# A change to a kernel

A Trainium2 kernel in Tile. Each change is traced through the code before it is run; then its result is given, and at the end why.

## The inputs

From the reference program:

~~~python
D_MODEL = 1024
BATCH = 1
SEQ = 512
DEPTH = 2
GRID_W = 64
CHUNK = 128
EPS = 1e-6
MIX_WIDTH = D_MODEL
RET_HEADS = 8
RET_DH = (MIX_WIDTH // 2) // RET_HEADS
RET_WIDTH = RET_HEADS * RET_DH
ROPE_BASE = 10000.0
NA_HEADS = 8
NA_DH = (MIX_WIDTH // 2) // NA_HEADS
NA_WIDTH = NA_HEADS * NA_DH
NA_WIN_R = 8
NA_WIN_C = 16
NA_QBLK = 16
AB_IN_DIM = 4 * RET_WIDTH + 3 * NA_WIDTH
SSD_INNER = 2 * D_MODEL
SSD_HEADDIM = 64
SSD_HEADS = SSD_INNER // SSD_HEADDIM
SSD_GROUPS = 4
SSD_HPG = SSD_HEADS // SSD_GROUPS
SSD_STATE = 128
SSD_CONV = 5
SSD_XBC = SSD_INNER + 2 * SSD_GROUPS * SSD_STATE
SSD_IN_DIM = SSD_INNER + SSD_XBC + 2 * SSD_HEADS
FFN_DIM = 2816
FFN_CONV = 3
N_EVEN = (DEPTH + 1) // 2
N_ODD = DEPTH // 2
CHUNK_2 = 64
N_MIXERS = 4
N_A = len(range(0, DEPTH, N_MIXERS))
N_B = len(range(1, DEPTH, N_MIXERS))
N_C = len(range(2, DEPTH, N_MIXERS))
N_D = len(range(3, DEPTH, N_MIXERS))
Q_BLOCK = 128
MLA_HEADS = 16
MLA_NOPE = 64
MLA_ROPE = 32
MLA_V = 64
def setup_inputs(seed=0):
    out = dict(first_inputs(seed))
    for name, value in second_inputs(seed + 1).items():
        if name != "x":
            out[name + "_2"] = value
    return out
def setup_inputs(seed=0):
    import zlib
    import numpy as np
    out = dict(_drawn_inputs(seed))
    spreads = {}
    factors = {'c_conv_b': 2.952,
     'norm_mix_2': 6.07,
     'norm_ffn_2': 3.682,
     'mla_q_norm_2': 8.0,
     'mla_kv_norm_2': 8.0,
     'mla_q_gain_2': 8.0,
     'mla_k_gain_2': 8.0,
     'mlstm_head_norm_2': 8.0}
    for name, (base, spread) in spreads.items():
        noise = np.random.default_rng([zlib.crc32(name.encode()), seed]).standard_normal(out[name].shape)
        drawn = base * np.exp(spread * noise) if base else spread * noise
        out[name] = __import__('jax').numpy.asarray(drawn.astype(out[name].dtype))
    for name, factor in factors.items():
        out[name] = (out[name] * factor).astype(out[name].dtype)
    return out
~~~

## The kernel

This version passes the check below. Parts that the changes do not touch are left out, as marked.

~~~python
from collections import deque
from contextlib import ExitStack
import numpy as np
import concourse.bacc as bacc
import concourse.bass as bass
import concourse.tile as tile
from concourse import mybir
from concourse.bass_utils import run_bass_kernel_spmd
F32 = mybir.dt.float32
F32R = mybir.dt.float32r
BF16 = mybir.dt.bfloat16
I32 = mybir.dt.int32
# ... lines 13 to 17 left out
P = 128
S = 512
D = 1024
KB = D // P
FF = 2816
FB = FF // P
# ... lines 24 to 26 left out
SLOT = 516
NSLOT = 78
def _layout(items):
    at, off = {}, 0
    for name, width in items:
        at[name] = (off, off + width)
# ... lines 33 to 103 left out
def pack(i):
# ... lines 105 to 110 left out
    na = np.concatenate([2048 + 512 * j + 128 * p + np.arange(128) for p in range(4) for j in range(3)])
# ... lines 112 to 149 left out
    a["w_if"] = _packT(i["mlstm_w_if_2"][0], np.tile(np.arange(8), 16))
# ... lines 151 to 158 left out
    for n, g in enumerate(gs):
# ... lines 160 to 169 left out
    put("qn", _cols(i["mla_q_norm_2"][0]))
# ... lines 171 to 181 left out
def weave(main, fill, ratio=1.0):
    tm = tf = 0.0
    live = True
    for c in main:
        tm += c
        while live and tf < tm * ratio:
            try:
                tf += next(fill)
            except StopIteration:
                live = False
        yield c
    if live:
        yield from fill
def chain(*gens):
    for g in gens:
        yield from g
def drain(*gens):
# ... lines 199 to 204 stand in the diff
        nc = self.nc
        def pool(name, bufs, **k):
            return ctx.enter_context(tc.tile_pool(name=name, bufs=bufs, **k))
        self.cp = pool("c", 1)
        self.wp = pool("w", 3)
        self.sp = pool("s", 1)
        self.mp = pool("m", 3)
        self.pp = pool("pp", 1, space=PSUM)
        self.dp = pool("dr", 1, space=DRAM)
        self.slots = deque(range(NSLOT))
        self.banks = deque(range(8))
        self.own = {}
        self.n = 0
        self.low = NSLOT
        self.prm = self.cp.tile([P, NPRM], F32, name="prm")
        self.cst = self.cp.tile([P, NCST], F32, name="cst")
        self.ones = self.cp.tile([P, P], F32, name="ones")
        self.idb = self.cp.tile([P, P], BF16, name="idb")
        self.mlab = self.cp.tile([P, P], BF16, name="mlab")
        self.mupb = self.cp.tile([P, P], BF16, name="mupb")
        self.mlowb = self.cp.tile([P, P], BF16, name="mlowb")
        self.sel = self.cp.tile([P, 64], F32R, name="sel")
# ... lines 227 to 229 left out
        nc.vector.tensor_copy(self.idb, self.c("id"))
# ... lines 231 to 233 left out
        nc.vector.tensor_add(self.sel, self.c("id")[:, 0:64], self.c("id")[:, 64:128])
    def p(self, name):
        s, e = PRM[name]
        return self.prm[:, s:e]
# ... lines 238 to 240 left out
    def T(self, *shape, dt=F32):
        shape = shape or (S,)
        i = self.slots.popleft()
        self.low = min(self.low, len(self.slots))
        self.n += 1
        full = self.sp.tile([P, SLOT], dt, tag=f"S{i}", name=f"v{self.n}")
        w = int(np.prod(shape))
        t = full[:, :w]
        if len(shape) == 2:
            t = t.rearrange("p (a b) -> p a b", b=shape[1])
        elif len(shape) == 3:
            t = t.rearrange("p (a b c) -> p a b c", b=shape[1], c=shape[2])
        self.own[id(t)] = (i, t)
        return t
    def R(self, *shape):
        return self.T(*shape, dt=F32R)
    def rel(self, *ts):
        for t in ts:
            if isinstance(t, (list, tuple)):
                self.rel(*t)
            else:
                self.slots.append(self.own.pop(id(t))[0])
    def bank(self):
        i = self.banks.popleft()
        self.n += 1
        t = self.pp.tile([P, S], F32, tag=f"B{i}", name=f"b{self.n}")
        self.own[id(t)] = (i, t)
        return t
    def brel(self, *ts):
        for t in ts:
            self.banks.append(self.own.pop(id(t))[0])
    def sm(self, tag, *shape, bufs=None):
        w = int(np.prod(shape))
        t = self.mp.tile([P, w], F32, tag=tag, name=f"{tag}_{self.n}", bufs=bufs)
        self.n += 1
        if len(shape) == 2:
            t = t.rearrange("p (a b) -> p a b", b=shape[1])
# ... lines 278 to 286 stand in the diff
        else:
# ... lines 288 to 294 stand in the diff
        self.nc.gpsimd.tensor_add(out, x, y)
    def wload(self, src):
        nc = self.nc
        w = src.shape[-1]
        self.n += 1
        raw = self.wp.tile([P, 1024], F32, tag="raw", name=f"wr{self.n}")[:, :w]
        hi = self.wp.tile([P, 1024], F32R, tag="whi", name=f"wh{self.n}")[:, :w]
        lo = self.wp.tile([P, 1024], F32R, tag="wlo", name=f"wl{self.n}")[:, :w]
        nc.sync.dma_start(out=raw, in_=src)
        nc.scalar.activation(hi, raw, AF.Copy)
        self.sub(lo, raw, hi.bitcast(F32))
        return hi, lo
    def mm3(self, ps, lh, ll, rh, rl, start, stop):
        mm = self.nc.tensor.matmul
# ... lines 309 to 314 stand in the diff
            ps = self.bank()
            parts = -(-kb // 8)
            k0 = 0
            for c in range(parts):
                kn = (kb - k0 + parts - c - 1) // (parts - c)
                wh, wl = self.wload(w[n][:, k0 * P:(k0 + kn) * P])
                for k in range(kn):
                    s = slice(k * P, (k + 1) * P)
                    kk = k0 + k
                    self.mm3(ps, wh[:, s], wl[:, s], xh[kk], xl[kk], kk == 0, kk == kb - 1)
                k0 += kn
                if c < parts - 1:
                    yield 0.648 * kn
            evac(n, ps)
            self.brel(ps)
            yield 0.648 * kn
    def gemm_N(self, w, kper, nc_, kb, X, evac, before=None, keep=False):
        xh, xl = X
        ps = [self.bank() for _ in range(4)]
        for ch in range(kb // kper):
            wh, wl = self.wload(w[ch])
            for kk in range(kper):
# ... lines 337 to 339 left out
                s = slice(kk * nc_, (kk + 1) * nc_)
                for tb in range(4):
                    t = slice(tb * P, (tb + 1) * P)
                    self.mm3(ps[tb][:, :nc_], xh[k][:, t], xl[k][:, t], wh[:, s], wl[:, s], k == 0, k == kb - 1)
            if ch == kb // kper - 1:
                evac(ps)
# ... lines 346 to 359 stand in the diff
        shape = list(out.shape)[1:]
        w = int(np.prod(shape))
        v, t = self.sm(f"nv{w}", *shape, bufs=2), self.sm(f"nt{w}", *shape, bufs=2)
        nc.vector.tensor_scalar(out=v, in0=src, scalar1=scale, scalar2=EPS, op0=ALU.mult, op1=ALU.add)
        nc.vector.tensor_scalar(out=t.bitcast(I32), in0=v.bitcast(I32), scalar1=1, scalar2=None,
                                op0=ALU.logical_shift_right)
        nc.vector.tensor_scalar(out=out.bitcast(I32), in0=t.bitcast(I32), scalar1=-1, scalar2=0x5F3759DF,
                                op0=ALU.mult, op1=ALU.add)
        for _ in range(3):
# ... lines 369 to 383 stand in the diff
    def bcast_sb(self, col):
        b = self.bcast(col)
        t = self.T()
# ... lines 387 to 405 stand in the diff
        u, s, s2, q = t
        nc.vector.scalar_tensor_tensor(out=u, in0=v, scalar=-1.0, in1=v, op0=ALU.mult, op1=ALU.min)
        nc.scalar.activation(u, u, AF.Exp)
        nc.vector.tensor_scalar_add(s, u, 2.0)
# ... lines 410 to 413 left out
        for k in (15, 13, 11, 9, 7, 5, 3):
            nc.vector.scalar_tensor_tensor(out=q, in0=q, scalar=1.0 / k, in1=s2, op0=ALU.add, op1=ALU.mult)
        nc.vector.scalar_tensor_tensor(out=q, in0=q, scalar=1.0, in1=s, op0=ALU.add, op1=ALU.mult)
        nc.vector.tensor_scalar(out=s, in0=v, scalar1=0.0, scalar2=0.5, op0=ALU.max, op1=ALU.mult)
# ... lines 418 to 449 stand in the diff
            self.brel(b)
    def spill(self, x, name):
        d = self.dp.tile([KB, P, S], F32, name=name)
        for k in range(KB):
# ... lines 454 to 456 left out
    def reload(self, xd):
        x = []
        for k in range(KB):
            t = self.T()
# ... lines 461 to 488 stand in the diff
            X[0].append(h)
            X[1].append(l)
            self.square(sqs, x[k], k)
        return f
    def mixer0(self, x, xd):
        nc = self.nc
        X, sqs = ([], []), []
        cs0, rampl, rampr = self.T(NCS0), self.T(384), self.T(384)
        held = []
        drain(self.gemm_N(self.a["w_rq"], 2, 512, KB, X, held.extend, self.first_rows(x, "g0", X, sqs), keep=True))
# ... lines 499 to 501 left out
        rc = self.rcol(sqs, D, "rc0")
        self.rel(sqs, x)
        rb = self.bcast_sb(rc)
        rc8 = self.sm("rc08", 4, bufs=1)
        nc.vector.tensor_scalar_mul(rc8, rc, 0.125)
# ... lines 507 to 514 left out
        def rot(nm, r):
            def f(ps):
                out = []
                for tb in range(4):
                    t = self.T(8, 2, 32)
                    nc.scalar.activation(t, ps[tb], AF.Copy, scale=r[:, tb:tb + 1])
                    cb = cos[:, tb:tb + 1, :].to_broadcast([P, 16, 32])
                    sb = sin[:, tb:tb + 1, :].to_broadcast([P, 8, 32])
                    o, s1 = self.T(8, 2, 32), self.T(8, 2, 32)
                    nc.vector.tensor_mul(o.rearrange("p a b c -> p (a b) c"), t.rearrange("p a b c -> p (a b) c"), cb)
                    nc.vector.tensor_mul(s1[:, :, 0, :], t[:, :, 1, :], sb)
                    nc.vector.tensor_mul(s1[:, :, 1, :], t[:, :, 0, :], sb)
                    nc.vector.tensor_sub(o[:, :, 0, :], o[:, :, 0, :], s1[:, :, 0, :])
                    nc.vector.tensor_add(o[:, :, 1, :], o[:, :, 1, :], s1[:, :, 1, :])
                    self.rel(t, s1)
                    out.append(o)
                nat[nm] = out
            return f
        V = {}
        def vev(ps):
            for tb in range(4):
# ... lines 536 to 543 left out
                for hf in range(2):
                    hi, lo = self.R(2, 3, 64), self.R(2, 3, 64)
                    src = vc[:, 4 * hf:4 * hf + 4, :].rearrange("p (q b) c -> p q b c", b=2)
# ... lines 547 to 554 left out
        def ret_pair(p):
# ... lines 556 to 567 left out
            Y = self.bank()
            first = True
            for hh in range(2):
# ... lines 571 to 580 left out
                for lb in range(4):
# ... lines 582 to 591 left out
                    wh, wl = self.R(), self.R()
# ... lines 593 to 604 left out
            sq, ys = self.T(), self.T()
# ... lines 606 to 618 left out
                nc.tensor.matmul(b[:, tb * P:(tb + 1) * P], re[:, tb].rearrange("p a b -> p (a b)"), self.c("id"),
                                 start=True, stop=True)
# ... lines 621 to 637 left out
        na = {}
        def naev(n, ps):
            p, j = divmod(n, 3)
            if j < 2:
# ... lines 642 to 647 left out
                hi, lo = self.R(), self.R()
# ... lines 649 to 653 left out
            else:
# ... lines 655 to 661 left out
                for hf in range(2):
                    b = self.bank()
                    src = w[hf].rearrange("p a b c -> p (a b c)")
                    for j in range(4):
                        nc.tensor.transpose(b[:, j * P:(j + 1) * P], src[:, j * P:(j + 1) * P], self.c("id"))
# ... lines 667 to 670 left out
        def na_pair(p):
            (qh, ql), (kh, kl), vn = na[p, 0], na[p, 1], na[p, 2]
            Ob = self.bank()
            for hf in range(2):
                for hh in range(2):
# ... lines 676 to 699 left out
                    b = self.bank()
# ... lines 701 to 707 left out
                    for j in range(2):
                        cb = 2 * hf + j
                        for kk in range(2):
                            nc.tensor.matmul(Ob[o, cb * P:(cb + 1) * P], vn[hf][:, 2 * j + kk, o], pt[:, 2 * j + kk],
                                             start=hf == 0 and j == 0 and kk == 0, stop=hf == 1 and j == 1 and kk == 1)
                    self.rel(pt)
                    yield 3.0
            self.rel(qh, ql, kh, kl, vn)
            hi, lo = self.R(), self.R()
            src = Ob.rearrange("p (b r c) -> p r b c", b=4, c=16)
            v4 = lambda t: t.rearrange("p (r b c) -> p r b c", b=4, c=16)
            nc.scalar.activation(v4(hi), src, AF.Copy)
            nc.vector.tensor_sub(v4(lo), src, v4(hi.bitcast(F32)))
            self.brel(Ob)
            O[4 + p] = (hi, lo)
            yield 1.0
        def nag(p):
            yield from self.gemm_T(self.a["w_na"], 3 * p, 3 * p + 3, KB, X, naev)
        rot("rq", rc)(held)
        self.brel(*held)
        drain(self.gemm_N(self.a["w_rk"], 2, 512, KB, X, rot("rk", rc8)),
              self.gemm_N(self.a["w_rv"], 2, 512, KB, X, vev))
        drain(weave(chain(ret_pair(0), ret_pair(1), ret_pair(2), ret_pair(3)),
                    chain(nag(0), nag(1)), 0.55))
        self.rel(list(V.values()), nat["rq"], nat["rk"], cs0, rampl, rampr)
        drain(weave(chain(na_pair(0), na_pair(1)), chain(nag(2), nag(3)), 1.2))
        drain(weave(chain(na_pair(2), na_pair(3)), self.gemm_T(self.a["w_rg"], 0, 4, KB, X, rgev), 0.8))
# ... lines 735 to 747 stand in the diff
        us = {}
        H = ([], [])
        def ev(n, ps):
            h, u = self.T(), self.T()
            q = prm[:, n]
            nc.vector.tensor_mul(h, ps, rb)
            nc.scalar.activation(u, h, AF.Identity, scale=q[:, 1:2], bias=q[:, 3:4])
            nc.vector.scalar_tensor_tensor(out=u[:, 1:], in0=h[:, :S - 1], scalar=q[:, 0:1], in1=u[:, 1:],
                                           op0=ALU.mult, op1=ALU.add)
            nc.vector.scalar_tensor_tensor(out=u[:, :S - 1], in0=h[:, 1:], scalar=q[:, 2:3], in1=u[:, :S - 1],
                                           op0=ALU.mult, op1=ALU.add)
            self.rel(h)
            us[n % 2] = u
            if n % 2:
                ge = self.T()
                nc.scalar.activation(ge, us[0], AF.Gelu_apprx_tanh)
                nc.vector.tensor_mul(ge, ge, us[1])
                hi, lo = self.split(ge)
                H[0].append(hi)
# ... lines 767 to 783 stand in the diff
        nat = {n: self.T(4, 64) for n in ("sl", "ecs", "tw", "dec")}
        hl = self.R()
        def dtev(n, ps):
            t = self.T()
            nc.vector.tensor_mul(t, ps, rb)
            nc.scalar.activation(t, t, AF.Identity, bias=self.p("dtb"))
            b = self.bank()
            for tb in range(4):
                nc.tensor.transpose(b[:, tb * P:(tb + 1) * P], t[:, tb * P:(tb + 1) * P], self.c("id"))
# ... lines 793 to 801 left out
            nc.vector.scalar_tensor_tensor(out=la, in0=d3, scalar=-1.0, in1=ea.unsqueeze(1).to_broadcast([P, 4, 64]),
                                           op0=ALU.mult, op1=ALU.mult)
            b = self.bank()
# ... lines 805 to 822 left out
            b = self.bank()
            for c in range(4):
                nc.tensor.transpose(b[:, c * P:(c + 1) * P], c2[:, c].rearrange("p a b -> p (a b)"), self.c("id"))
# ... lines 826 to 830 left out
        def xev(n, ps):
# ... lines 832 to 860 left out
                nc.tensor.transpose(b[:, c * P:(c + 1) * P], src(c), self.c("id"))
            return b
        Y = {}
        def scan(g):
# ... lines 865 to 891 left out
            xs, hs, H = {}, {}, [None, None]
# ... lines 893 to 935 left out
            W = {}
# ... lines 937 to 953 left out
            sqs = []
            yb = {}
            def intra(i):
# ... lines 957 to 971 left out
                y, y2, sq = self.T(), self.T(), self.T()
# ... lines 973 to 978 left out
                nc.scalar.activation(sq, y2, AF.Square)
                Y[g, pr] = self.split(y2, self.p("cng")[:, n:n + 1])
                self.rel(y2)
                if pr in (1, 2):
                    self.pool_add(sqs[0], sqs[0], sq)
                    self.rel(sq)
                else:
                    sqs.append(sq)
            weigh(0, 0)
            weigh(1, 0)
            yield 2.0
            for n in range(3):
                for d in range(2):
# ... lines 992 to 994 left out
                    yield 3.0
# ... lines 996 to 999 left out
            yield 2.0
# ... lines 1001 to 1003 left out
            yield 2.0
            decay(1)
            yield 3.0
            for i in range(8):
                if i + 2 < 8:
                    decay(i + 2)
                yield 1.5
                intra(i)
                yield 2.5
            self.rel(cb, xn, inter)
            rg = self.rcol(sqs, 512, f"rg{g}")
            self.rel(sqs)
            Y[g, "r"] = self.bcast_sb(rg)
# ... lines 1017 to 1062 stand in the diff
            self.nc.vector.tensor_add(t, x[n], ps)
            self.rel(x[n])
            x[n] = t
        return f
    def mla(self, x):
# ... lines 1068 to 1074 stand in the diff
        cq, ckv = ([], []), ([], [])
        kr = self.T(4, 32)
        ssr = self.sm("ssr", 4, bufs=1)
        def lat(nm, dst, gain):
            def f(n, ps):
                t = self.T()
                nc.scalar.activation(t, ps, AF.Square)
                sq[nm].append(t)
                h, l = self.split(ps, self.p(gain)[:, n:n + 1])
                dst[0].append(h)
                dst[1].append(l)
            return f
# ... lines 1087 to 1089 left out
        def krev(n, ps):
            t = self.T()
            nc.vector.tensor_mul(t, ps, rb)
            b = self.bank()
            for tb in range(4):
                nc.tensor.transpose(b[:, tb * P:(tb + 1) * P], t[:, tb * P:(tb + 1) * P], self.c("id"))
            self.rel(t)
            u, w, v = self.T(4, 32), self.T(4, 32), self.T(4, 32)
            nc.scalar.activation(u, b.rearrange("p (t h) -> p t h", h=P)[:, :, 0:32], AF.Copy)
            self.brel(b)
            nc.scalar.activation(w, u, AF.Square)
            nc.vector.tensor_reduce(out=ssr, in_=w, op=ALU.add, axis=AX.X)
            nc.vector.tensor_mul(u, u, kg.unsqueeze(1).to_broadcast([P, 4, 32]))
            nc.vector.tensor_mul(w[:, :, 0:16], u[:, :, 0:16], cos)
            nc.vector.tensor_mul(w[:, :, 16:32], u[:, :, 16:32], cos)
            nc.vector.tensor_mul(v[:, :, 0:16], u[:, :, 16:32], sin)
            nc.vector.tensor_mul(v[:, :, 16:32], u[:, :, 0:16], sin)
            nc.vector.tensor_sub(kr[:, :, 0:16], w[:, :, 0:16], v[:, :, 0:16])
            nc.vector.tensor_add(kr[:, :, 16:32], w[:, :, 16:32], v[:, :, 16:32])
            self.rel(u, v, w)
# ... lines 1110 to 1117 stand in the diff
            b, v = self.colsum(sq[nm])
            self.rel(sq[nm])
            nc.vector.tensor_mul(r, v[:, :, 0], r2)
            self.brel(b)
            self.rsqrt(r, r, 1.0 / dim)
            nc.vector.tensor_mul(r, r, rc)
            nc.vector.tensor_mul(rr, r, r)
        self.rel(X, rb)
        qg = self.p("qgain")
        tabs = self.T(4, 4, 16)
        for n, (t, g) in enumerate(((cos, 0), (cos, 1), (self.c("nsin2").rearrange("p (t c) -> p t c", c=16), 1), (sin, 0))):
            nc.gpsimd.tensor_mul(tabs[:, :, n], t, qg[:, 16 * g:16 * g + 16].unsqueeze(1).to_broadcast([P, 4, 16]))
        Q = {}
        def nat(w, nc_, kb, C):
            W = [self.wload(w[:, k * nc_:min(kb, k + 2) * nc_]) for k in range(0, kb, 2)]
            for tb in range(4):
                ps = self.bank()
                t = slice(tb * P, (tb + 1) * P)
                for k in range(kb):
                    wh, wl = W[k // 2]
                    s = slice(k % 2 * nc_, (k % 2 + 1) * nc_)
                    self.mm3(ps[:, :nc_], C[0][k][:, t], C[1][k][:, t], wh[:, s], wl[:, s], k == 0, k == kb - 1)
                yield tb, ps
                self.brel(ps)
        def proj(qd):
            ss = self.sm("qss", 4, 4, bufs=2)
            Q[qd, "q"] = []
            for tb, ps in nat(self.a["w_uq"][qd], 384, 3, cq):
# ... lines 1146 to 1148 left out
                nc.scalar.activation(s, pv, AF.Square)
# ... lines 1150 to 1157 left out
                Q[qd, "q"].append(o)
# ... lines 1159 to 1167 left out
            for tb, ps in nat(self.a["w_ukv"][qd], 512, 2, ckv):
# ... lines 1169 to 1175 left out
                hi, lo = self.R(2, 3, 64), self.R(2, 3, 64)
                nc.gpsimd.memset(hi[:, :, 1, :].bitcast(F32), 0.0)
                nc.gpsimd.memset(lo[:, :, 1, :].bitcast(F32), 0.0)
                src = ps[:, 256:512].rearrange("p (q b c) -> p q b c", b=2, c=64)
                r = rkv[:, tb:tb + 1]
                hs, ls = hi[:, :, 0:3:2, :], lo[:, :, 0:3:2, :]
# ... lines 1182 to 1201 left out
        def load(h):
            qd, hh = divmod(h, 4)
            qk = []
            for nm in ("q", "k"):
                b = self.bank()
                for tb in range(4):
                    nc.tensor.transpose(b[:96, tb * P:(tb + 1) * P], Q[qd, nm][tb][:, hh, :], self.c("id"))
                hi, lo = self.R(), self.R()
# ... lines 1210 to 1246 left out
                nc.tensor.transpose(b[:, qb * P:(qb + 1) * P], Pn[qb][:, kb * P:(kb + 1) * P], self.c("id"))
# ... lines 1248 to 1255 left out
        def value(h, kb):
# ... lines 1257 to 1265 left out
            if kb == 3:
                self.rel(hd[h][2])
                if hh == 1:
                    hi, lo = self.split(ob[pr])
# ... lines 1270 to 1274 left out
        def pre_o():
            for n in range(KB):
                ps = self.bank()
                wh, wl = self.wload(self.a["w_o2"][n][:, 0:6 * P])
# ... lines 1279 to 1283 left out
                yield 3.9
        def take(gen, n):
            for _ in range(n):
                next(gen, None)
        drain(proj(0))
# ... lines 1289 to 1291 left out
        for u in range(64 + LV + 1):
# ... lines 1293 to 1299 left out
            if u == 50:
                self.rel(cq, ckv, kr, tabs)
                x.clear()
                x.extend(self.reload(xd))
# ... lines 1304 to 1306 left out
            if u + 3 < 64 and (u + 3) % 4 == 0:
                if (u + 3) % 16 == 0:
                    drain(gens[(u + 3) // 16])
# ... lines 1310 to 1312 left out
        drain(fo)
        for n in range(KB):
            ps = self.bank()
            if n % 4 == 0:
                wh, wl = self.wload(self.a["w_o2b"][n // 4])
            for k in range(2):
                s = slice((2 * (n % 4) + k) * P, (2 * (n % 4) + k + 1) * P)
                self.mm3(ps, wh[:, s], wl[:, s], O[0][6 + k], O[1][6 + k], k == 0, k == 1)
            self.resid(x)(n, ps)
            self.brel(ps)
        self.rel(O)
        return x
# ... lines 1325 to 1331 stand in the diff
        for hf in range(2):
            H = ([], [])
            def ev(n, ps):
                t, h = self.T(), self.T()
                nc.scalar.activation(t, ps, AF.Relu)
                nc.vector.tensor_mul(h, t, t)
                hi, lo = self.split(h)
                H[0].append(hi)
                H[1].append(lo)
                self.rel(t, h)
            def ev2(n, ps):
                t, o = self.T(), self.T()
                nc.vector.tensor_mul(t, ps, rb)
                nc.vector.tensor_add(o, x[n], t)
                self.rel(x[n], t)
# ... lines 1347 to 1353 stand in the diff
            drain(self.gemm_T(w2, 0, KB, 16, H, ev2))
            self.rel(H)
        self.rel(rb)
        return x
# ... lines 1358 to 1364 stand in the diff
        def ifev(n, ps):
            t = self.T()
            nc.vector.tensor_mul(t, ps, rb)
            b15 = self.sm("b15", 1, bufs=1)
            nc.vector.tensor_scalar_mul(b15, self.p("bif"), 1.0 / 15)
            nc.scalar.activation(t, t, AF.Tanh, scale=1.0 / 15, bias=b15)
            b = self.bank()
            for tb in range(4):
                nc.tensor.transpose(b[:, tb * P:(tb + 1) * P], t[:, tb * P:(tb + 1) * P], self.c("id"))
# ... lines 1374 to 1381 left out
            b = self.bank()
# ... lines 1383 to 1393 left out
            b = self.bank()
            for c in range(4):
                nc.tensor.transpose(b[:, c * P:(c + 1) * P], rep[:, c].rearrange("p a b -> p (a b)"), self.c("id"))
            self.rel(rep)
            at, M = self.T(), self.T()
            nc.vector.tensor_copy(at, b)
            self.brel(b)
            nc.vector.tensor_tensor_scan(out=M, data0=at, data1=at, initial=0.0, op0=ALU.max, op1=ALU.max)
            self.rel(at)
            nc.scalar.activation(hl, M, AF.Copy)
            nc.vector.tensor_sub(hl[64:128, :], M[64:128, :], hl[64:128, :].bitcast(F32))
            b = self.bank()
            for c in range(4):
                nc.tensor.transpose(b[:, c * P:(c + 1) * P], M[:, c * P:(c + 1) * P], self.c("id"))
# ... lines 1408 to 1418 left out
        def mvev(cg):
            def f(ps):
                for tb in range(4):
                    hi, lo = self.R(2, 258), self.R(2, 258)
                    src = ps[tb].rearrange("p (a b) -> p a b", b=256)
                    r = rc[:, tb:tb + 1]
                    nc.gpsimd.memset(hi[:, :, 256:258].bitcast(F32), 1.0)
                    nc.gpsimd.memset(lo[:, :, 256:258].bitcast(F32), 0.0)
                    nc.scalar.activation(hi[:, :, 0:256], src, AF.Copy, scale=r)
                    nc.vector.scalar_tensor_tensor(out=lo[:, :, 0:256], in0=src, scalar=r,
                                                   in1=hi[:, :, 0:256].bitcast(F32), op0=ALU.mult, op1=ALU.subtract)
                    V[tb, cg] = (hi, lo)
# ... lines 1431 to 1438 left out
        def head(h):
# ... lines 1440 to 1442 left out
            M = self.T()
# ... lines 1444 to 1448 left out
            W = []
            for sb in range(4):
                s = slice(sb * P, (sb + 1) * P)
                n0 = min(sb * P, 256)
# ... lines 1453 to 1465 left out
                wh, wl = self.R(), self.R()
# ... lines 1467 to 1473 left out
            for tb in range(4):
                b = self.bank()
                t = slice(tb * P, (tb + 1) * P)
                for sb in range(tb + 1):
                    vh, vl = V[sb, h // 2]
                    self.mm3(b[:, :258], W[sb][0][:, t], W[sb][1][:, t], vh[:, h % 2], vl[:, h % 2],
# ... lines 1480 to 1487 left out
                nc.scalar.activation(v, u, AF.Square, accum_out=ss)
                self.rsqrt(ss, ss, 1.0 / 256)
                nc.vector.tensor_scalar_mul(u, u, ss)
                self.rel(v)
                fin.append(u)
                yield 1.5
            self.rel(W)
            for j in range(2):
                b = self.bank()
                for tb in range(4):
                    nc.tensor.transpose(b[:, tb * P:(tb + 1) * P], fin[tb][:, j * P:(j + 1) * P], self.c("id"))
                n = 2 * h + j
                t = self.T()
                nc.vector.scalar_tensor_tensor(out=t, in0=b, scalar=self.p("hn")[:, n:n + 1], in1=G[n],
                                               op0=ALU.mult, op1=ALU.mult)
                self.brel(b)
                hi, lo = self.split(t)
                self.rel(t, G[n])
                O[0].append(hi)
                O[1].append(lo)
                yield 1.5
# ... lines 1509 to 1511 left out
        def qkg(h):
            return self.gemm_T(self.a["w_mqk"], 2 * h, 2 * h + 2, KB, X, qkev)
        def og(h):
            return self.gemm_T(self.a["w_mo"], 2 * h, 2 * h + 2, KB, X, oev)
        def vg(c):
# ... lines 1517 to 1523 stand in the diff
        drain(head(3))
        self.rel(hl)
        drain(self.gemm_T(self.a["w_o3"], 0, KB, KB, O, self.resid(x)))
        self.rel(O)
        return x
def build(tc, a, stages=99):
    nc = tc.nc
    with ExitStack() as ctx:
# ... lines 1532 to 1534 left out
        for n in range(KB):
            t = k.T()
            nc.scalar.dma_start(out=t, in_=a["xT"][n])
            x.append(t)
# ... lines 1539 to 1551 left out
        if isinstance(stages, int):
# ... lines 1553 to 1555 left out
        for n, t in enumerate(x):
# ... lines 1557 to 1559 left out
def kernel(**inputs):
    arrays = pack(inputs)
    nc = bacc.Bacc("TRN2", target_bir_lowering=False, num_devices=1)
    aps = {n: nc.dram_tensor("in_" + n, v.shape, mybir.dt.from_np(v.dtype), kind="ExternalInput").ap()
# ... lines 1564 to 1569 left out
~~~

## The check

Each version is built for the chip and then run in the instruction-level simulator with its race detector on. The run must end, and the outputs must be finite and agree with the reference within bounds. A version can fail by a data race, a semaphore race, a deadlock, NaN or inf, wrong values, a read of memory that it has not written, or a refusal by the build. The simulator fills memory that was never written with NaN and refuses most reads of bytes that still belong to an earlier tile. Tile gives a tile its slot at its first write; tiles of one tag take their slots in the order in which the code first writes them, while other ready work may be reordered; a deadlock over slots is found when the kernel is built. The race detector takes semaphore waits and drains, with what follows from them, as order. Queue order serves between TensorE's matmuls and transposes, except in the row-tile case below; on another engine it does not order a compute instruction's write after an earlier compute instruction's read, whatever the distance. It also counts as data races, when nothing orders them, two engines on one PSUM bank and 32-partition quadrant, reads included; two matmuls from different row tiles of one tiling mode into one bank and quadrant; and two Pool instructions in which different Q7 cores both read or both write the same 16 partitions, the cores being counted from each operand's start partition. A wait on an engine's compute instruction covers its earlier compute instructions. Most reads of SBUF or PSUM bytes last written under another tensor's name are refused, padding included.

## Change 1, to the kernel above

~~~diff
--- before.py
+++ after.py
@@ -199,6 +199,58 @@
     for g in gens:
         for _ in g:
             pass
+class Post:
+    def __init__(self, net, st, g, xd, tag, tail, steps, done):
+        self.net, self.st, self.g, self.xd, self.tag = net, st, g, xd, tag
+        self.tail, self.steps, self.done = tail, steps, done
+        self.x = []
+        self.at = [0, 0]
+        self.rb = [None, None]
+    def stats(self, hf):
+        tbs = range(2 * hf, 2 * hf + 2)
+        self.rc = self.net.rcol(self.st["sq"], D, f"{self.tag}{hf}", tbs)
+    def rows(self, hf):
+        self.rb[hf] = self.net.bcast(self.rc, range(2 * hf, 2 * hf + 2))
+    def apply(self, hf, upto):
+        n = self.net
+        hs = slice(hf * S // 2, (hf + 1) * S // 2)
+        for k in range(self.at[hf], upto):
+            m, x = self.st["m"][k][:, hs], self.x[k][:, hs]
+            n.nc.vector.scalar_tensor_tensor(out=m, in0=m, scalar=n.p(self.g)[:, k:k + 1], in1=self.rb[hf][:, hs],
+                                             op0=ALU.mult, op1=ALU.mult)
+            n.nc.vector.tensor_add(x, x, m)
+            if k == KB - 1:
+                n.brel(self.rb[hf])
+            if hf:
+                n.rel(self.st["m"][k])
+        self.at[hf] = max(upto, self.at[hf])
+    def finish(self, firsts):
+        n = self.net
+        self.x.extend(n.reload(self.xd))
+        drain(self.tail(0))
+        W = []
+        for i, _ in enumerate(self.tail(1)):
+            if i in (0, 2, 4):
+                W.append(n.wload_s(firsts[i // 2]))
+            if i == self.steps[0]:
+                self.stats(0)
+            if i == self.steps[1]:
+                self.rows(0)
+                self.apply(0, 2)
+        self.done()
+        return W
+    def ready(self, hf, k):
+        if hf == 0:
+            self.apply(0, min(k + 2, KB))
+            if k == 2:
+                self.stats(1)
+                self.net.rel(self.st["sq"])
+            if k == 5:
+                self.rows(1)
+            if k == KB - 1:
+                self.apply(1, 1)
+        else:
+            self.apply(1, min(k + 2, KB))
 class Net:
     def __init__(self, ctx, tc, a):
         self.tc, self.nc, self.a = tc, tc.nc, a
@@ -278,9 +330,12 @@
         elif len(shape) == 3:
             t = t.rearrange("p (a b c) -> p a b c", b=shape[1], c=shape[2])
         return t
-    def split(self, src, scale=None, src2=None):
+    def split(self, src, scale=None):
+        hi, lo = self.R(), self.R()
+        self.split_to(hi, lo, src, scale)
+        return hi, lo
+    def split_to(self, hi, lo, src, scale=None):
         nc = self.nc
-        hi, lo = self.R(), self.R()
         if scale is None:
             nc.scalar.activation(hi, src, AF.Copy)
             nc.vector.tensor_sub(lo, src, hi.bitcast(F32))
@@ -288,7 +343,6 @@
             nc.scalar.activation(hi, src, AF.Copy, scale=scale)
             nc.vector.scalar_tensor_tensor(out=lo, in0=src, scalar=scale, in1=hi.bitcast(F32),
                                            op0=ALU.mult, op1=ALU.subtract)
-        return hi, lo
     def sub(self, out, x, y):
         self.nc.vector.tensor_sub(out, x, y)
     def pool_add(self, out, x, y):
@@ -309,6 +363,12 @@
         mm(ps, lh, rh, start=start, stop=False)
         mm(ps, lh, rl, start=False, stop=False)
         mm(ps, ll, rh, start=False, stop=stop)
+    def wload_s(self, src):
+        w = src.shape[-1]
+        self.n += 1
+        raw = self.wp.tile([P, 1024], F32, tag="raw", name=f"wr{self.n}")[:, :w]
+        self.nc.sync.dma_start(out=raw, in_=src)
+        return [self.split(raw[:, j:j + S]) for j in range(0, w, S)]
     def gemm_T(self, w, n0, n1, kb, X, evac):
         xh, xl = X
         for n in range(n0, n1):
@@ -346,14 +406,14 @@
                 if not keep:
                     self.brel(*ps)
             yield 2.592 * kper
-    def colsum(self, sqs, rhs=None):
+    def colsum(self, sqs, rhs=None, tbs=range(4)):
         b = self.bank()
         rhs = self.ones[:, 0:2] if rhs is None else rhs
         v = b[:, 0:8].rearrange("p (a b) -> p a b", b=2)
         for n, sq in enumerate(sqs):
-            for tb in range(4):
+            for tb in tbs:
                 self.nc.tensor.matmul(v[:, tb, :], sq[:, tb * P:(tb + 1) * P], rhs,
-                                      start=n == 0 and tb == 0, stop=n == len(sqs) - 1 and tb == 3)
+                                      start=n == 0 and tb == tbs[0], stop=n == len(sqs) - 1 and tb == tbs[-1])
         return b, v
     def rsqrt(self, out, src, scale):
         nc = self.nc
@@ -369,15 +429,16 @@
             nc.vector.tensor_mul(t, out, out)
             nc.vector.scalar_tensor_tensor(out=t, in0=t, scalar=-0.5, in1=v, op0=ALU.mult, op1=ALU.mult)
             nc.vector.scalar_tensor_tensor(out=out, in0=t, scalar=1.5, in1=out, op0=ALU.add, op1=ALU.mult)
-    def rcol(self, sqs, dim, tag):
-        b, v = self.colsum(sqs)
+    def rcol(self, sqs, dim, tag, tbs=range(4)):
+        b, v = self.colsum(sqs, None, tbs)
         r = self.sm(tag, 4, bufs=1)
-        self.rsqrt(r, v[:, :, 0], 1.0 / dim)
+        s = slice(tbs[0], tbs[-1] + 1)
+        self.rsqrt(r[:, s], v[:, s, 0], 1.0 / dim)
         self.brel(b)
         return r
-    def bcast(self, col):
+    def bcast(self, col, tbs=range(4)):
         b = self.bank()
-        for tb in range(4):
+        for tb in tbs:
             self.nc.tensor.matmul(b[:, tb * P:(tb + 1) * P], col[:, tb:tb + 1].to_broadcast([P, P]), self.c("id"),
                                   start=True, stop=True)
         return b
@@ -387,19 +448,6 @@
         self.nc.scalar.activation(t, b, AF.Copy)
         self.brel(b)
         return t
-    def sumsq(self, srcs):
-        acc = None
-        for s in srcs:
-            sq = self.T()
-            self.nc.scalar.activation(sq, s, AF.Square)
-            if acc is None:
-                acc = sq
-            else:
-                na = self.T()
-                self.pool_add(na, sq, acc)
-                self.rel(sq, acc)
-                acc = na
-        return acc
     def softplus(self, out, v, w):
         nc = self.nc
         t = [self.T(w) for _ in range(4)]
@@ -418,32 +466,53 @@
         nc.vector.tensor_add(q, q, s)
         nc.vector.tensor_scalar_mul(out, q, 2.0)
         self.rel(t)
-    def enter(self, xs, g, tag, firsts):
-        W = [self.wload(w) for w in firsts]
+    def enter(self, xs, g, tag, firsts, more):
+        X, sqs = ([], []), []
         ps = [self.bank() for _ in firsts]
-        X, x, sqs = ([], []), [], []
-        for k, xk in enumerate(xs):
-            x.append(xk)
-            h, l = self.split(xk, self.p(g)[:, k:k + 1])
-            X[0].append(h)
-            X[1].append(l)
-            s = slice(k * P, (k + 1) * P)
-            for (wh, wl), b in zip(W, ps):
-                self.mm3(b, wh[:, s], wl[:, s], h, l, k == 0, k == KB - 1)
-            self.square(sqs, xk, k)
-        rc = self.rcol(sqs, D, tag)
-        self.rel(sqs)
+        if isinstance(xs, list):
+            x, halves = xs, [slice(0, S)]
+            W = [self.wload_s(w) for w in firsts]
+            ready = None
+        else:
+            x, halves = xs.x, [slice(0, S // 2), slice(S // 2, S)]
+            W = xs.finish(firsts)
+            ready = xs.ready
+        for n, hs in enumerate(halves):
+            for k in range(KB):
+                if ready:
+                    ready(n, k)
+                if n == 0:
+                    X[0].append(self.R())
+                    X[1].append(self.R())
+                h, l = X[0][k][:, hs], X[1][k][:, hs]
+                self.split_to(h, l, x[k][:, hs], self.p(g)[:, k:k + 1])
+                for w, b in zip(W, ps):
+                    wh, wl = w[k // 4]
+                    s = slice(k % 4 * P, (k % 4 + 1) * P)
+                    self.mm3(b[:, hs], wh[:, s], wl[:, s], h, l, k == 0, k == KB - 1)
+                self.square(sqs, x[k][:, hs], k, hs)
+        self.rel(W)
+        for n, w in enumerate(more):
+            b = self.bank()
+            wh, wl = self.wload(w)
+            for k in range(KB):
+                s = slice(k * P, (k + 1) * P)
+                self.mm3(b, wh[:, s], wl[:, s], X[0][k], X[1][k], k == 0, k == KB - 1)
+            ps.append(b)
+            if n == 0:
+                rc = self.rcol(sqs, D, tag)
+                self.rel(sqs)
         return x, X, rc, ps
-    def square(self, sqs, src, n):
-        sq = self.T()
-        self.nc.scalar.activation(sq, src, AF.Square)
+    def square(self, sqs, src, n, hs=slice(0, S)):
         if n in (0, KB - 1):
-            sqs.append(sq)
+            if len(sqs) <= n // (KB - 1):
+                sqs.append(self.T())
+            self.nc.scalar.activation(sqs[-1][:, hs], src, AF.Square)
         else:
-            na = self.T()
-            self.pool_add(na, sq, sqs[0])
-            self.rel(sq, sqs[0])
-            sqs[0] = na
+            sq = self.T()
+            self.nc.scalar.activation(sq[:, hs], src, AF.Square)
+            self.pool_add(sqs[0][:, hs], sq[:, hs], sqs[0][:, hs])
+            self.rel(sq)
     def flush(self, ps, evac):
         for n, b in enumerate(ps):
             evac(n, b)
@@ -461,28 +530,33 @@
             self.nc.sync.dma_start(out=t, in_=xd[k])
             x.append(t)
         return x
-    def postnorm(self, st, g, xd, tag):
-        nc = self.nc
-        x = self.reload(xd)
-        rc = self.rcol(st["sq"], D, tag)
-        self.rel(st["sq"])
-        rb = self.bcast(rc)
-        for k in range(KB):
-            t, o = self.T(), self.T()
-            nc.vector.scalar_tensor_tensor(out=t, in0=st["m"][k], scalar=self.p(g)[:, k:k + 1], in1=rb,
-                                           op0=ALU.mult, op1=ALU.mult)
-            nc.vector.tensor_add(o, x[k], t)
-            self.rel(x[k], t, st["m"][k])
-            if k == KB - 1:
-                self.brel(rb)
-            yield o
     def evac_m(self, st):
-        def f(n, ps):
-            self.square(st["sq"], ps, n)
-            m = self.T()
-            self.nc.vector.tensor_copy(m, ps)
-            st["m"].append(m)
+        def f(n, ps, hs=slice(0, S)):
+            self.square(st["sq"], ps[:, hs], n, hs)
+            if len(st["m"]) <= n:
+                st["m"].append(self.T())
+            self.nc.vector.tensor_copy(st["m"][n][:, hs], ps[:, hs])
         return f
+    def gemm_tail(self, w, n0, n1, kb, X, evac, free=None):
+        W = {}
+        xh, xl = X
+        def run(hf):
+            hs = slice(hf * S // 2, (hf + 1) * S // 2)
+            for n in range(n0, n1):
+                ps = self.bank()
+                for k in range(kb):
+                    if hf == 0 and k % 8 == 0:
+                        W[n, k // 8] = self.wload(w[n][:, k * P:min(k + 8, kb) * P])
+                    wh, wl = W[n, k // 8]
+                    s = slice(k % 8 * P, (k % 8 + 1) * P)
+                    self.mm3(ps[:, hs], wh[:, s], wl[:, s], xh[k][:, hs], xl[k][:, hs], k == 0, k == kb - 1)
+                    if k == kb - 1:
+                        evac(n, ps, hs)
+                        self.brel(ps)
+                        yield 0.324
+                    else:
+                        yield 0.324
+        return run
     def first_rows(self, x, g, X, sqs):
         def f(k):
             h, l = self.split(x[k], self.p(g)[:, k:k + 1])
@@ -735,13 +809,13 @@
         self.rel(X, rb)
         st = {"m": [], "sq": []}
         Xo = ([o[0] for o in O], [o[1] for o in O])
-        drain(self.gemm_T(self.a["w_o0"], 0, KB, KB, Xo, self.evac_m(st)))
-        self.rel(Xo)
-        return self.postnorm(st, "g1", xd, "rp0")
+        drain(self.gemm_T(self.a["w_o0"], 0, 5, KB, Xo, self.evac_m(st)))
+        tail = self.gemm_tail(self.a["w_o0"], 5, KB, KB, Xo, self.evac_m(st))
+        return Post(self, st, "g1", xd, "rp0", tail, (5, 16), lambda: self.rel(Xo))
     def ffn(self, x, l):
         nc = self.nc
         wu = self.a[f"w_up{l}"]
-        x, X, rc, ps = self.enter(x, f"g{4 * l + 2}", f"rcf{l}", [wu[0], wu[1], wu[2]])
+        x, X, rc, ps = self.enter(x, f"g{4 * l + 2}", f"rcf{l}", [wu[0], wu[1], wu[2]], [wu[3], wu[4]])
         xd = self.spill(x, f"xf{l}")
         rb = self.bcast_sb(rc)
         prm = self.p(f"ffn{l}").rearrange("p (n c) -> p n c", c=4)
@@ -767,17 +841,17 @@
                 H[1].append(lo)
                 self.rel(us[0], us[1], ge)
         self.flush(ps, ev)
-        drain(self.gemm_T(wu, 3, 2 * FB, KB, X, ev))
+        drain(self.gemm_T(wu, 5, 2 * FB, KB, X, ev))
         self.rel(X, rb)
         st = {"m": [], "sq": []}
-        drain(self.gemm_T(self.a[f"w_dn{l}"], 0, KB, FB, H, self.evac_m(st)))
-        self.rel(H)
-        return self.postnorm(st, f"g{4 * l + 3}", xd, f"rpf{l}")
+        drain(self.gemm_T(self.a[f"w_dn{l}"], 0, KB - 1, FB, H, self.evac_m(st)))
+        tail = self.gemm_tail(self.a[f"w_dn{l}"], KB - 1, KB, FB, H, self.evac_m(st))
+        return Post(self, st, f"g{4 * l + 3}", xd, f"rpf{l}", tail, (4, 15), lambda: self.rel(H))
     def ssd(self, x):
         nc = self.nc
         RS, RS3 = 0.7, 0.6
         wx = self.a["w_xbc"]
-        x, X, rc, ps = self.enter(x, "g4", "rc1", [self.a["w_dt"][0], wx[0], wx[1]])
+        x, X, rc, ps = self.enter(x, "g4", "rc1", [self.a["w_dt"][0], wx[0], wx[1]], [wx[2], wx[3]])
         xd = self.spill(x, "xs")
         rb = self.bcast_sb(rc)
         conv = self.p("conv").rearrange("p (n c) -> p n c", c=6)
@@ -1017,46 +1091,56 @@
             yield 1.0
         m = [None] * 8
         st = {"m": [], "sq": []}
-        def oproj(g):
-            for n2 in range(4):
-                wh, wl = self.wload(self.a["w_co"][g, n2])
-                for j in range(2):
-                    n = 2 * n2 + j
-                    ps = self.bank()
-                    for k in range(4):
-                        s = slice((4 * j + k) * P, (4 * j + k + 1) * P)
-                        self.mm3(ps, wh[:, s], wl[:, s], Y[g, k][0], Y[g, k][1], k == 0, k == 3)
-                    t = self.T()
-                    nc.vector.tensor_mul(t, ps, Y[g, "r"])
-                    self.brel(ps)
-                    if m[n] is None:
-                        m[n] = t
-                    else:
-                        t2 = self.T()
-                        nc.vector.tensor_add(t2, t, m[n])
-                        self.rel(t, m[n])
-                        m[n] = t2
-                    if g == 3:
-                        self.square(st["sq"], m[n], n)
-                        st["m"].append(m[n])
-                    yield 2.6
+        full = slice(0, S)
+        def omm(g, n, w, hs):
+            ps = self.bank()
+            for k in range(4):
+                s = slice((4 * (n % 2) + k) * P, (4 * (n % 2) + k + 1) * P)
+                self.mm3(ps[:, hs], w[0][:, s], w[1][:, s], Y[g, k][0][:, hs], Y[g, k][1][:, hs], k == 0, k == 3)
+            t = self.T()
+            nc.vector.tensor_mul(t[:, hs], ps[:, hs], Y[g, "r"][:, hs])
+            self.brel(ps)
+            if g == 0:
+                m[n] = t
+                return
+            nc.vector.tensor_add(m[n][:, hs], t[:, hs], m[n][:, hs])
+            self.rel(t)
+            if g == 3:
+                self.square(st["sq"], m[n][:, hs], n, hs)
+        def oproj(g, n1=KB):
+            for n in range(n1):
+                if n % 2 == 0:
+                    w = self.wload(self.a["w_co"][g, n // 2])
+                omm(g, n, w, full)
+                yield 2.6
+            if n1 == KB:
+                orel(g)
+        def orel(g):
             for k in range(4):
                 self.rel(Y[g, k])
             self.rel(Y[g, "r"])
+        W = {}
+        def tail(hf):
+            for n in range(2, KB):
+                if hf == 0 and n % 2 == 0:
+                    W[n // 2] = self.wload(self.a["w_co"][3, n // 2])
+                omm(3, n, W[n // 2], slice(hf * S // 2, (hf + 1) * S // 2))
+                yield 1.3
         def xbc(g):
             yield from self.gemm_T(self.a["w_xbc"], 6 * g, 6 * g + 6, KB, X, xev)
         def zg(g):
             yield from self.gemm_T(self.a["w_z"], 4 * g, 4 * g + 4, KB, X, zev)
         self.flush(ps, lambda n, b: dtev(n, b) if n == 0 else xev(n - 1, b))
-        drain(self.gemm_T(wx, 2, 6, KB, X, xev))
+        drain(self.gemm_T(wx, 4, 6, KB, X, xev))
         drain(weave(scan(0), chain(zg(0), xbc(1)), RS))
         drain(weave(scan(1), chain(zg(1), oproj(0), xbc(2)), RS))
         drain(weave(scan(2), chain(zg(2), xbc(3), zg(3)), RS))
         self.rel(X, rb)
         drain(weave(scan(3), chain(oproj(1), oproj(2)), RS3))
-        drain(oproj(3))
+        drain(oproj(3, 2))
         self.rel(list(nat.values()), hl)
-        return self.postnorm(st, "g5", xd, "rp1")
+        st["m"] = m
+        return Post(self, st, "g5", xd, "rp1", tail, (1, 4), lambda: orel(3))
     def resid(self, x):
         def f(n, ps):
             t = self.T()
@@ -1068,7 +1152,8 @@
         nc = self.nc
         LT, LV = 6, 7
         wk = self.a["w_dkv"]
-        x, X, rc, ps = self.enter(x, "g8", "rc2", [wk[0], wk[1], wk[2]])
+        x, X, rc, ps = self.enter(x, "g8", "rc2", [wk[0], wk[1], wk[2]],
+                                  [self.a["w_dq"][0], self.a["w_dq"][1]])
         xd = self.spill(x, "xm")
         rb = self.bcast_sb(rc)
         sq = {"q": [], "kv": []}
@@ -1110,8 +1195,9 @@
         rq, rkv = self.sm("rcq", 4, bufs=1), self.sm("rckv", 4, bufs=1)
         rq2, rkv2 = self.sm("rcq2", 4, bufs=1), self.sm("rckv2", 4, bufs=1)
         latkv = lat("kv", ckv, "kvn")
-        self.flush(ps, lambda n, b: latkv(n, b) if n < 2 else krev(n, b))
-        drain(self.gemm_T(self.a["w_dq"], 0, 3, KB, X, lat("q", cq, "qn")))
+        latq = lat("q", cq, "qn")
+        self.flush(ps, lambda n, b: latkv(n, b) if n < 2 else krev(n, b) if n == 2 else latq(n - 3, b))
+        drain(self.gemm_T(self.a["w_dq"], 2, 3, KB, X, latq))
         r2 = self.sm("rc2s", 4, bufs=1)
         nc.vector.tensor_mul(r2, rc, rc)
         for nm, r, rr, dim in (("kv", rkv, rkv2, 256), ("q", rq, rq2, 384)):
@@ -1325,7 +1411,7 @@
     def mlp(self, x, l):
         nc = self.nc
         w1 = self.a[f"w_f1{l}"]
-        x, X, rc, ps = self.enter(x, f"g{9 + 2 * l}", f"rcm{l}", [w1[0], w1[1], w1[2]])
+        x, X, rc, ps = self.enter(x, f"g{9 + 2 * l}", f"rcm{l}", [w1[0], w1[1], w1[2]], [w1[3], w1[4]])
         r2 = self.sm(f"rcm2{l}", 4, bufs=1)
         nc.vector.tensor_mul(r2, rc, rc)
         rb = self.bcast_sb(r2)
@@ -1347,7 +1433,7 @@
                 x[n] = o
             if hf == 0:
                 self.flush(ps, ev)
-            drain(self.gemm_T(w1, 16 if hf else 3, 16 * hf + 16, KB, X, ev))
+            drain(self.gemm_T(w1, 16 if hf else 5, 16 * hf + 16, KB, X, ev))
             if hf:
                 self.rel(X)
             w2 = self.a[f"w_f2{l}"][:, :, 2048 * hf:2048 * (hf + 1)]
@@ -1358,7 +1444,7 @@
     def mlstm(self, x):
         nc = self.nc
         wq = self.a["w_mqk"]
-        x, X, rc, ps = self.enter(x, "g10", "rc3", [self.a["w_if"][0], wq[0], wq[1]])
+        x, X, rc, ps = self.enter(x, "g10", "rc3", [self.a["w_if"][0], wq[0], wq[1]], [wq[2], wq[3]])
         rb = self.bcast_sb(rc)
         gn = {n: self.sm("gt" + n, 4, 4, bufs=1) for n in ("a", "em")}
         hl = self.R()
@@ -1517,7 +1603,7 @@
             return self.gemm_N(self.a["w_mv"][c], 2, 512, KB, X, mvev(c))
         self.flush(ps, lambda n, b: ifev(n, b) if n == 0 else qkev(n - 1, b))
         drain(vg(0))
-        drain(weave(head(0), chain(og(0), qkg(1)), 1.2))
+        drain(weave(head(0), chain(og(0)), 1.2))
         drain(weave(head(1), chain(og(1), qkg(2), vg(1)), 2.0))
         drain(weave(head(2), chain(og(2), qkg(3), og(3)), 1.5))
         self.rel(X, rb)
~~~

### Trace

1. Hunks, in order.
 - New `Post`: finishes a residual branch in two 256-column halves. It uses `st["m"]`, `st["sq"]`, one `bcast` bank per half, and tags `{tag}0` and `{tag}1`.
 - `split` / `split_to`: the halves of the R pair become caller-supplied; `src2` goes.
 - `wload_s`: a `raw` tile, then two split pairs of S-slots per 1024 columns.
 - `colsum`, `rcol`, `bcast`: take a `tbs` range, giving new tags `nv2` and `nt2`.
 - `sumsq` is removed. `enter` gets halves and `more`. `square` gets `hs` and accumulates in place.
 - `postnorm` is removed; `evac_m` takes `hs`; `gemm_tail` is added.
 - mixer0, ffn and ssd return `Post`; ssd's `oproj` is re-cut into `omm`, `oproj`, `orel` and `tail`.
 - mla, mlp and mlstm feed two `more` weights; their following gemm ranges shift.

2. Yield counts against `finish`. It acts at `i in (0, 2, 4)` and at `steps`. mixer0's tail covers n=5..7 with kb=8, so 24 yields, steps 5 and 16. ffn's tail covers n=7 with kb=22, so 22 yields, steps 4 and 15. ssd's tail covers n=2..7 with one yield each, so i=0..5, steps 1 and 4. All three `firsts` load, and both steps are reached, in each case.

3. Do the weights kept from `tail(0)` to `tail(1)` exceed the pool's three buffers? mixer0 keeps W[5,0], W[6,0], W[7,0]. ffn keeps W[7,0], W[7,1], W[7,2] (k=0, 8, 16). ssd keeps W[1], W[2], W[3]. That is three `whi` and three `wlo` each time, against `pool("w", 3)`. While they are held only `wload_s` runs, and it takes `raw` alone, whose earlier tiles were last read by their splits. No slot cycle arises here.

4. Banks. `enter` takes three in `ps` before `xs.finish(firsts)`. The tail adds one, `rb[0]` one, and `stats` one briefly: six at most. Later come `rb[0]`, `rb[1]` and the three: five. After both halves `apply` has called `n.brel(self.rb[hf])`, so `more` plus `rcol` needs at most five or six of eight.

5. S-slots, at the largest printed point, ffn's `finish`: H is 22 x 2 = 44, `m` 8, reloaded x 8, `sq` 2, W 3 x 4 = 12. The sum is 74 of 78, and `apply` works in place. After `self.done()` frees H, X takes 16 of those. The `popleft` calls stay within the deque on these lines.

6. PSUM accumulation in halves. `self.mm3(b[:, hs], ..., k == 0, k == KB - 1)` starts a second group in columns 256..511 after the first has stopped. The Trainium skill's PSUM page says a starting matmul clears the bits of the whole bank but not the data; the first half takes no further accumulation, so its sums survive. `gemm_tail` uses a separate bank for each (n, hf). In `colsum`, `start` falls on the first tb of the range and the rest overwrite through cleared bits, as before.

7. `rcol` over two blocks: `r[:, s]` with s of 0..1 or 2..3 is written, and `rows(hf)` reads only those columns. `stats(1)` rebinds `self.rc` in `ready(0, 2)`, after `rows(0)` ran in `finish`. The columns each reader takes are written first, so this holds.

8. `square` on the branch side, mixer0. `gemm_T` evacuates n=0..4 with the full range: n=0 appends `sqs[0]` and writes 512 columns; n=1..4 add into it. Tail half 0: n=5 and 6 add in columns 0..255; n=7 has `len(sqs)` = 1 <= 1, appends `sqs[1]`, writes its first half. Half 1: n=7 has length 2, and `sqs[-1]` is `sqs[1]`, the right tile. ssd does n=0 and 1 in full through `oproj(3, 2)`; its n=7 follows the same route. The branch statistics are complete.

9. `square` on the `enter` side, with a `Post`. Here k runs over 0..7 for each half, so n=0 is visited twice.
 - Half 0, k=0: `len(sqs) <= 0` holds, `sqs[0]` is appended, columns 0..255 are written.
 - Half 0, k=1..6: `self.pool_add(sqs[0][:, hs], sq[:, hs], sqs[0][:, hs])` on columns 0..255, already written.
 - Half 0, k=7: length 1 <= 1, `sqs[1]` is appended, columns 0..255 are written.
 - Half 1, k=0: length is 2, `2 <= 0` is false, nothing is appended, and `self.nc.scalar.activation(sqs[-1][:, hs], src, AF.Square)` goes to `sqs[-1]`, which is now `sqs[1]`, columns 256..511.
 - Half 1, k=1: `pool_add` reads `sqs[0][:, 256:512]`.

10. Does anything write `sqs[0][:, 256:512]` before that read? `sqs` is local to `enter` and its tiles come from `self.T()` inside `square`. The only writers of `sqs[0]` are the half 0 activation and the in-place adds, and no memset covers it. So the first add of half 1 reads bytes that this tile never wrote. At k=7 of half 1 the misplaced x0 square in `sqs[1]` is overwritten too, so that term would be lost besides.

11. Whose bytes are they? Slots come by `self.slots.popleft()` from a queue returned by `append`, and mixer0 has gone through many allocations before this point, so the S-tag very probably holds a retired tile's data in columns 256..511. Such a read is refused. If the bytes were fresh they would be NaN, still memory not written by its tile.

12. When is this path first taken? mixer0 returns `Post(...)`, whose consumer in the passing kernel was an `enter` fed by a non-list; `ffn` passes its x to `self.enter(...)`, where `isinstance(xs, list)` is false and two halves are formed. The calling lines of `build` are left out, but the class only makes sense with that consumer. The same path serves the other `Post` consumers.

13. Remaining places. The `flush` indices match: ssd maps n=0 to dt and 1..4 to wx[0..3], and `gemm_T(wx, 4, 6)` follows. mla maps 3 and 4 to latq 0 and 1, with n=2 following. ffn and mlp resume at 5. mlstm's flush gives qkev 0..3, so dropping `qkg(1)` (2..3) matches. In ssd `m[n]` is added in place and `tail` starts at n=2, after `oproj(3, 2)`.

14. Could something stop the build earlier? In code order every slot and bank is given back after its last use, so no cycle shows; the new small tags add well under a kilobyte, and the pool total cannot be formed because the parameter widths are not printed. The fault of steps 9 and 10 lies in a true data path: the GpSimd add depends on no writer for those columns, so it is met on every schedule. The forecast is a refused read of unwritten or stale bytes in the first ffn's `enter`, at the second half's first accumulating add.

Verdict before the run: it reads memory that it has not written, or goes out of bounds (chance of passing: 3 in 100).

### Result

The version read memory that it had not written, or went out of bounds.

~~~text
RuntimeError: Attempt to read data for sbuf tensor v647_3108 (id: 590) accessed memory that's potentially conflicting with
  - v434_2010 (line 298, 
~~~

## Trying a fix

Steps 9 and 10 found it: v647 is likely `sqs[0]`, read in columns 256..511. Line 298 is the `self.sp.tile` line in `T`, where retired v434 was made; the message is cut after it. `square` must choose its accumulator by `n`, not `sqs[-1]`.

~~~diff
--- before.py
+++ after.py
@@ -508,5 +508,5 @@
             if len(sqs) <= n // (KB - 1):
                 sqs.append(self.T())
-            self.nc.scalar.activation(sqs[-1][:, hs], src, AF.Square)
+            self.nc.scalar.activation(sqs[n // (KB - 1)][:, hs], src, AF.Square)
         else:
             sq = self.T()
~~~

For n = 0 the index is 0 and for n = 7 it is 1, so each half initialises `sqs[0]` before its adds and keeps the first square. Full-width callers and the branch tails select the same tile as before. No slot or bank is added. What remains is a second fault hidden in the later stages, such as a slot count or a wait cycle around left-out lines; the printed counts show none. Chance of passing: 83 in 100.

The patched version passed the check.

The pass confirms that choosing the accumulator by `n` cures the fault: both halves now start `sqs[0]` before adding to it, and x0's square is kept. It takes back no part of the change and leaves both halves in place; no other printed place shows the same slip. The feared later fault did not appear. The pass does not show which `enter` raised the message, and the patched version was not run on a chip.

## Why change 1 failed

The deciding rule is the check's: most reads of bytes that still belong to an earlier tile are refused, a GpSimd add's among them. Before the change `square` was protected because it wrote each square over all 512 columns of a fresh tile, and each sum into another fresh tile, so no add could read a column left unwritten.

A chip would be harmed too (not run). By the code, the sum of squares for columns 256..511 would start from leftover bytes, and the misplaced x0 term would be overwritten at k=7, giving a wrong norm.

The trace in hindsight. The forecast was right, by the right cause. Step 9 decided it, with step 10 finding no other writer of those columns. Step 11's "very probably holds a retired tile's data" was a guess, and the result bears it out: the message names an earlier tile. Step 12 rested on the left-out calling lines of `build`; the message does not say which `enter` met the fault, so "the first ffn's `enter`" stays likely. On step 14, the failing version did get through the build, and the pass of the patched version shows that no second fault was hidden behind the first under this check.

To carry over. When a loop over blocks is split into halves that revisit the same accumulator list, run the second half by hand and check that each index, such as `sqs[-1]`, still names the tile meant by the block number, and that every column an add reads was first written in that tile.
